# A change to a kernel

A Trainium2 kernel in raw Bass. Each change is traced through the code before it is run; then its result is given, and at the end why.

## The inputs

From the reference program:

~~~python
D_MODEL = 1024
BATCH = 1
SEQ = 256
DEPTH = 1
CHUNK = 64
N_MEM = 256
SB_HEADS = 8
SB_HEAD_DIM = 64
SB_WIDTH = SB_HEADS * SB_HEAD_DIM
SB_BLOCK = 128
CONV_CH = 256
CONV_WIDTH = 31
SSM_CH = 256
SSM_GROUP = 16
SSM_GROUPS = SSM_CH // SSM_GROUP
SSM_STATE = 64
MIX_WIDTH = SB_WIDTH + CONV_CH + SSM_CH
IN_PROJ = 3 * SB_WIDTH + 2 * CONV_CH + SSM_CH
XA_HEADS = 4
XA_HEAD_DIM = D_MODEL // XA_HEADS
XA_WIDTH = XA_HEADS * XA_HEAD_DIM
FFN_HIDDEN = ((int(math.ceil(8 * D_MODEL / 3)) + 255) // 256) * 256
EPS = 1e-6
DEPTH_2 = 2
GRID_W = 64
QBLOCK = 128
NORM_EPS = 1e-6
ROPE_THETA = 10000.0
NEG_INF = -1e30
MLA_HEADS = 8
MLA_Q_RANK = 384
MLA_KV_RANK = 256
MLA_NOPE = 64
MLA_ROPE = 32
MLA_V = 64
DIL_PAIRS = ((128, 1), (512, 4), (2048, 16))
DIL_HALF = 64
DIL_SLOTS = 4
DIL_GROUPS = len(DIL_PAIRS)
DIL_HEADS = DIL_SLOTS * DIL_GROUPS
DIL_HEAD_DIM = 64
GQA_HEADS = 16
GQA_KV_HEADS = 4
GQA_HEAD_DIM = 64
FFN_HIDDEN_2 = -(-8 * D_MODEL // (3 * 256)) * 256
def setup_inputs(seed=0):
    out = dict(first_inputs(seed))
    for name, value in second_inputs(seed + 1).items():
        if name != "x":
            out[name + "_2"] = value
    return out
def setup_inputs(seed=0):
    import zlib
    import numpy as np
    out = dict(_drawn_inputs(seed))
    spreads = {}
    factors = {'norm_mix_g': 2.799,
     'sb_q_norm_g': 8.0,
     'sb_k_norm_g': 8.0,
     'conv_ln_g': 5.487,
     'conv_ln_b': 5.408,
     'ssm_lam_re': 8.0,
     'branch_norm_g': 3.388,
     'norm_xa_g': 8.0,
     'norm_mem_g': 8.0,
     'xa_q_norm_g': 8.0,
     'xa_k_norm_g': 8.0,
     'norm_ffn_g': 4.391,
     'mix_norm_ab_2': 8.0,
     'mla_q_norm_2': 8.0,
     'mla_kv_norm_2': 8.0,
     'mix_norm_c_2': 8.0,
     'gqa_q_norm_2': 8.0,
     'gqa_k_norm_2': 8.0,
     'ffn_norm_2': 3.854,
     'final_norm_2': 2.837}
    for name, (base, spread) in spreads.items():
        noise = np.random.default_rng([zlib.crc32(name.encode()), seed]).standard_normal(out[name].shape)
        drawn = base * np.exp(spread * noise) if base else spread * noise
        out[name] = __import__('jax').numpy.asarray(drawn.astype(out[name].dtype))
    for name, factor in factors.items():
        out[name] = (out[name] * factor).astype(out[name].dtype)
    return out
~~~

## The kernel

This version passes the check below. Parts that the changes do not touch are left out, as marked.

~~~python
import math
from contextlib import ExitStack
import concourse.bass as bass
from concourse import mybir
F32 = mybir.dt.float32
F32R = mybir.dt.float32r
ALU = mybir.AluOpType
ACT = mybir.ActivationFunctionType
AX = mybir.AxisListType
P = 128
T = 256
TT = T // P
D = 1024
KC = D // P
# ... lines 15 to 18 left out
SLOTS = 3
LN_EXP_TABLES = "natural_log_exp_and_others"
VECTORS = [
# ... lines 22 to 28 left out
ROW = {}
_r = 0
for _n, _k in VECTORS:
    ROW[_n] = _r
    _r += _k
ROWS = _r
# ... lines 35 to 41 left out
        self.pieces = []
# ... lines 43 to 45 left out
        self.bank = {}
# ... lines 47 to 49 left out
        self.tiles = 0
# ... lines 51 to 56 left out
    def tile(self, name, idx, engine, ends=None, bank=None):
        self.tile_no[name, idx] = self.tiles
        self.bank_no[name, idx] = len(self.ring)
        self.bank[name, idx] = len(self.ring) % 4 if bank is None else bank
# ... lines 61 to 95 left out
def make_plan():
# ... lines 97 to 129 left out
    p.tile("lat", 0, "act")
    p.tile("lat", 1, "act", ("ab", "lat", 0))
    p.tile("lat", 2, "act")
    p.tile("lat", 3, "act", ("ab", "lat", 1))
    p.tile("lat", 4, "act")
    p.tile("lat", 5, "dve", ("ab", "lat", 2))
# ... lines 136 to 163 left out
    p.splits = [s for s in p.splits if s[0] < len(p.pieces)]
    p.split_no = {s: n for n, s in enumerate(p.splits)}
# ... lines 166 to 173 stand in the diff
    names += [("xq", h, 1) for h in range(4)]
    names += [("norm", 3, 0), ("norm", 4, 0), ("lat", 0, 2), ("lat", 1, 1), ("norm", 5, 0), ("norm", 6, 0)]
    names += [("g", j, 1) for j in G_ORDER]
    names += [("norm", 7, 0)]
    no, group, at = {}, {}, 0
    for n, (name, idx, k) in enumerate(names):
# ... lines 180 to 230 left out
def build(nc, ins, out, consts, const_at, early_consts):
    plan = make_plan()
    stat_no, group_no = make_stats()
    pieces = plan.pieces
    ctx = ExitStack()
    with ctx:
        def sb(name, shape, dt=F32):
            return ctx.enter_context(nc.sbuf_tensor(name, shape, dt))
        def sem(name):
            return ctx.enter_context(nc.semaphore(name))
        bank = [ctx.enter_context(nc.psum_tensor(f"bank{i}", [P, 512], F32)) for i in range(8)]
# ... lines 242 to 244 left out
        xT = sb("xT", [P, KC, T])
        act_hi = sb("act_hi", [P, KC, T], F32R)
        act_lo = sb("act_lo", [P, KC, T], F32R)
        mem_pair = sb("mem_pair", [P, 2, KC, T], F32R)
        mem_hi, mem_lo = mem_pair[:, 0], mem_pair[:, 1]
        cst = sb("cst", [P, early_consts])
        ones = sb("ones", [P, P])
        negones = sb("negones", [P, P])
        eps = sb("eps", [P, 1])
        col = sb("col", [P, ROWS])
        log_dt = sb("log_dt", [P, 16])
        tap = sb("tap", [P, 62])
        qscale = sb("qscale", [P, 4])
        sq = sb("sq", [P, 2, 512])
        rms = sb("rms", [P, 2, 512])
        hf = sb("hf", [P, 2, 512])
# ... lines 261 to 281 left out
        ident, blocks, negtri, seen = (const(n) for n in ("ident", "blocks", "negtri", "seen"))
# ... lines 283 to 287 left out
        x_tok = room(TT, D, at=0)
        m_tok = room(TT, D)
        rows = room(P, at=after_kv)
        tap_rows = room(P)
# ... lines 292 to 298 left out
        gate = room(2, T)
# ... lines 300 to 309 left out
        o_sb = room(4, T)
# ... lines 311 to 332 left out
        lat = room(6, T, at=0)
# ... lines 334 to 352 left out
        final_gain = room(D)
        y_tok = room(TT, D)
        hid_hi, hid_lo = act_hi[:, 0:2, :], act_lo[:, 0:2, :]
        x_rms = sb("x_rms", [P, T])
        x_eps = sb("x_eps", [P, T])
# ... lines 358 to 366 stand in the diff
        s_split_hi = sem("weights_hi_ready"); s_split_lo = sem("weights_lo_ready")
        tile_done = sem("tile_done")
        ev = {"act": sem("tile_evacuated_act"), "dve": sem("tile_evacuated_dve")}
        act_step = sem("act_step"); dve_step = sem("dve_step"); pool_step = sem("pool_step")
        s_tr = sem("transposed"); s_trev = sem("transposes_evacuated")
        s_sq = sem("squares_ready"); s_ss = sem("squares_summed")
        s_rms = sem("rms_ready")
        s_hf = sem("normed_ready"); s_hhi = sem("act_hi_ready"); s_h = sem("act_ready")
        s_res = sem("residual_ready")
        s_xsq = sem("x_squares_ready"); s_acc = sem("x_squares_added"); s_xss = sem("x_squares_summed")
        s_xhi = sem("x_hi_ready"); s_xlo = sem("x_lo_ready")
        s_colx = sem("x_rms_columns_out"); s_col = sem("x_rms_columns"); s_den = sem("mean_square_ready")
        ev["res"] = s_res
        s_gate_e = sem("gate_exp_ready"); s_gate = sem("gate_scaled"); s_up = sem("up_scaled"); s_hsum = sem("hidden_halves_added"); s_act = sem("gate_activated"); s_ff = sem("hidden_ready")
        s_ffhi = sem("hidden_hi_ready"); s_fflo = sem("hidden_lo_ready")
        s_coef = sem("ssm_coef"); s_angle = sem("ssm_angle")
        s_bc_nat = sem("ssm_matrices_laid"); s_bcT = sem("ssm_matrices_transposed"); s_bc_ev = sem("ssm_matrices_ready")
        s_bu = sem("bu_done"); s_bu_ev = sem("bu_evacuated"); s_bu_free = sem("bu_used")
        s_state = sem("states_ready"); s_yq = sem("ssm_y_done"); s_y = sem("ssm_y_ready")
        s_z = sem("sb_scores"); s_ln = sem("sb_log1p"); s_l = sem("sb_softplus"); s_incl = sem("sb_sums")
        s_w = sem("sb_weights"); s_sbo = sem("sb_out"); s_sbev = sem("sb_out_evacuated")
        s_rotr = sem("rotations_ready"); s_conv_in = sem("conv_in_ready"); s_diag = sem("conv_diagonals_ready")
        s_cv = sem("conv_taps_done"); s_cvp = sem("conv_parts_out"); s_cvs = sem("conv_parts_summed")
        s_cvy = sem("conv_evacuated")
        s_conv = sem("conv_step"); s_conv_pe = sem("conv_products"); s_conv_act = sem("conv_act")
# ... lines 392 to 401 left out
        def ring_bank(name, idx):
            return bank[plan.bank[name, idx]]
        def tile_value(name, idx):
            return plan.tile_no[name, idx] + 1
        def evac_wait(eng, name, idx):
            who, n = plan.evac[name, idx]
            eng.wait_ge(ev[who], n)
        def split_value(g, h):
            return plan.split_no[g, h] + 1
# ... lines 411 to 422 left out
        def half_words(g):
            kc, n = piece_shape(pieces[g]) if not str(pieces[g][0]).startswith("ffn") else (8, 256)
            return kc * n // 2
        def weights(name):
            g = plan.piece_no[name]
            kc, n = piece_shape(name)
            return [w[g % SLOTS][:, 0:kc * n].rearrange("p (c n) -> p c n", c=kc) for w in (whi, wlo)]
        SQ = {k: v for k, v in group_no.items()}
# ... lines 431 to 437 stand in the diff
                                                + [("g", j) for j in G_ORDER])}
        BRANCH_TILES = ((4, 6), (6, 8), (0, 2), (2, 4))
        LAT_TILES = ((0, 2), (2, 3), (3, 5))
        RES = {2: 0, 3: 1, 4: 2, 5: 3, 6: 4, 7: 5}
        XT = {n: KC * k for n, k in RES.items()}
        CONV_CENTRED, CONV_NORMED, CONV_OUT = 1, 2, 3
        SLOT_A, SLOT_B = 0, 1
        NORM_GAIN = {0: ROW["norm_mix_g"], 1: ROW["norm_mem_g"], 2: ROW["norm_xa_g"], 3: ROW["norm_ffn_g"],
                     4: ROW["mix_norm_ab_2"], 5: ROW["ffn_norm_2"], 6: ROW["mix_norm_c_2"],
                     7: ROW["ffn_norm_2"] + 8}
        FFN_WEIGHTS = [(ins["ffn_w_in"][0], ins["ffn_w_out"][0]),
                       (ins["ffn_w_in_2"][0], ins["ffn_w_out_2"][0]),
                       (ins["ffn_w_in_2"][1], ins["ffn_w_out_2"][1])]
        XA_UNITS = [(h, (2 * h, 2 * h + 2)) for h in range(4)]
        MLA_UNITS = [(4 + h // 2, (h // 2, h // 2 + 1)) if h % 2 else None for h in range(8)]
        OHI = {no: no + 1 for no in range(8)} | {("dil", k): 9 + k for k in range(2)} | {no: no + 3 for no in range(8, 16)}
        XA_BANKS = (7, 2, 6, 7)
# ... lines 455 to 461 stand in the diff
            return bank[a % 2 if a < 12 else a % 4]
        def bu_bank(s):
            return {0: 5, 1: 6}.get(s, 4)
        conv_banks = (bank[7], bank[6])
        def lat_flat(a, b):
            return lat[:, a:b, :].rearrange("p c t -> p (c t)")
# ... lines 468 to 474 stand in the diff
                return ev["dve"], plan.evac[name, 2 * idx + 1][1]
            if name == "g":
                return ev["dve"], (plan.evac["gq", 2 * idx + 1] if idx < 4 else plan.evac["gk", 1])[1]
            if name == "ln":
                return s_conv, CONV_NORMED
            if name == "branch":
                return s_hf, HF["branch", 0] + {1: 1, 2: 2, 0: 4}[idx]
            return s_hf, HF["lat", 0] + (2 if idx == 0 else 3)
        block = ctx.enter_context(nc.Block())
        @block.sync
        def _(sp):
            def dst(g, kc, n):
                return raw[g % SLOTS][:, 0:kc * n].rearrange("p (c n) -> p c n", c=kc)
            def slot_free(g):
                if g >= SLOTS:
                    sp.wait_ge(s_split_lo, max(split_value(g - SLOTS, 0), split_value(g - SLOTS, 1)))
# ... lines 491 to 496 left out
            def load(name):
                g = plan.piece_no[name]
                kc, n = piece_shape(name)
                slot_free(g)
                landed = s_landed[g % SLOTS]
                kind, j = name[0], name[-1]
                if kind == "w_in":
                    src = columns(ins["w_in"][0], kc, W_IN[name[1]] + 256 * j, n)
                elif kind == "ab":
                    src = columns(ins["w_in_ab_2"][0], kc, AB[name[1]] + 256 * j, n)
                elif kind == "uq":
                    src = ins["mla_w_uq_2"][0].rearrange("(c p) h d -> p c (h d)", p=P)[:, :, 384 * j:384 * j + n]
                elif kind == "ukv":
                    src = ins["mla_w_ukv_2"][0].rearrange("(c p) h d -> p c (h d)", p=P)
                elif kind == "gq":
                    w = ins["gqa_w_q_2"][0].rearrange("(c p) (h d) -> p c h d", p=P, d=64)
                    for r in range(2):
                        for half in range(2):
                            head = 8 * (j // 2) + 4 * half + 2 * (j % 2) + r
                            sp.dma_start(dst(g, kc, n)[:, :, 128 * r + 64 * half:128 * r + 64 * half + 64],
                                         w[:, :, head, :]).then_inc(landed, 16)
                    return
                elif kind == "gqa_wo":
                    w = ins["gqa_w_o_2"][0].rearrange("(g k r d) n -> k d g r n", g=2, k=2, r=4, d=64)
                    for half in range(2):
                        for pair in range(2):
                            sp.dma_start(dst(g, kc, n)[64 * half:64 * half + 64, 4 * pair:4 * pair + 4, :],
                                         w[half, :, pair, :, 256 * j:256 * j + n]).then_inc(landed, 16)
                    return
                else:
                    src = columns(ins[PLAIN[kind]][0], kc, 256 * j, n)
                sp.dma_start(dst(g, kc, n), src).then_inc(landed, 16)
            def load_ffn(f):
                w_in, w_out = FFN_WEIGHTS[f]
                gates = w_in.rearrange("(c p) n -> p c n", p=P)
                base = plan.ffn_piece[f]
                def chunk(i, steady):
                    for k in range(3):
                        g = base + k
                        if steady:
                            v1 = max(split_value(g + 3, 0), split_value(g + 3, 1))
                            v2 = max(split_value(g + 6, 0), split_value(g + 6, 1))
                            if isinstance(i, int):
                                sp.wait_ge(s_split_lo, max(split_value(g + 3 * i - 3, 0), split_value(g + 3 * i - 3, 1)))
                            else:
                                sp.wait_ge(s_split_lo, (i - 2) * (v2 - v1) + v1)
                        else:
                            slot_free(g)
                        landed = s_landed[g % SLOTS]
                        if k < 2:
                            to = raw[g % SLOTS][:, :].rearrange("p (c h n) -> p c h n", c=KC, h=2)
                            for half in range(2):
                                sp.dma_start(to[:, :, half, :],
                                             gates[:, :, bass.ds(i * 256 + half * HIDDEN + k * 128, 128)]).then_inc(landed, 16)
                        else:
                            to = raw[g % SLOTS][:, :].rearrange("p (j n) -> p j n", j=2)
                            sp.dma_start(to, w_out[bass.ds(i * 256, 256), :].rearrange("(j p) n -> p j n", p=P))\
                              .then_inc(landed, 16)
                chunk(0, False)
# ... lines 556 to 564 stand in the diff
                    for half in range(2):
                        sp.dma_start(rows[r0:r0 + 1, 64 * half:64 * half + 64], v[0:1, :]).then_inc(s_rows, 16)
                else:
                    flat = v if len(v.shape) == 1 else (v.rearrange("a n -> (a n)") if len(v.shape) == 2
# ... lines 569 to 575 stand in the diff
                        done.add(f)
                        load_ffn(f)
                else:
                    load(name)
            by_token = out[0].rearrange("(t p) d -> p t d", p=P)
            sp.wait_ge(s_fine, 2)
            sp.dma_start(by_token[:, 0, :], y_tok[:, 0, :]).then_inc(s_store, 16)
            for half in range(2):
                sp.wait_ge(s_fine, 3 + half)
                at_ = slice(512 * half, 512 * half + 512)
                sp.dma_start(by_token[:, 1, at_], y_tok[:, 1, at_]).then_inc(s_store, 16)
            sp.wait_ge(s_store, 48)
        @block.gpsimd
        def _(pool):
            pool.memset(ones[:], 1.0).then_inc(pool_step, 1)
            pool.memset(negones[:], -1.0).then_inc(pool_step, 1)
# ... lines 592 to 597 stand in the diff
                pool.dma_start(c_raw[:, k, :, :], ins[n][0].rearrange("(a g) h q -> (g h) a q", a=2)).then_inc(s_bc, 16)
            pool.dma_start(pw2, ins["conv_pw2_w"][0].rearrange("(c p) n -> p c n", p=P)).then_inc(s_wsmall, 16)
            pool.dma_start(glu, ins["ssm_glu_w"][0].rearrange("(c p) n -> p c n", p=P)).then_inc(s_wsmall, 16)
            def add_squares(n):
# ... lines 602 to 606 left out
                pool.tensor_tensor(x_sum[:], hf[:, 0, :], hf[:, 1, :], ALU.add).then_inc(s_acc, 1)
                for j in range(2):
                    pool.wait_ge(s_xsq, at_ + 3 + j)
                    pool.wait_ge(s_acc, at_ + 1 + j)
                    pool.tensor_tensor(x_sum[:], x_sum[:], hf[:, j, :], ALU.add).then_inc(s_acc, 1)
# ... lines 612 to 615 left out
            pool.dma_start(late, consts[:, early_consts:]).then_inc(s_late, 16)
            for n in range(4, 8):
                add_squares(n)
            pool.dma_start(final_gain, ins["final_norm_2"].rearrange("(a n) -> a n", a=1).to_broadcast([P, D])).then_inc(s_gain, 16)
        @block.scalar
        def _(act):
# ... lines 622 to 626 left out
            def split(g, h):
                landed, free = split_waits(g, h)
                if free is not None:
                    act.wait_ge(tile_done, free)
                act.wait_ge(s_landed[g % SLOTS], landed)
                n = half_words(g)
                act.activation(whi[g % SLOTS][:, h * n:h * n + n], raw[g % SLOTS][:, h * n:h * n + n], ACT.Copy)\
                   .then_inc(s_split_hi, 1)
            def after(name, idx):
                for g, h in plan.ends[name, idx]:
                    if g < len(pieces):
                        split(g, h)
            def tile_in(name, idx):
                act.wait_ge(tile_done, tile_value(name, idx))
                return ring_bank(name, idx)
# ... lines 642 to 646 left out
            def squares(stat, number, src, width):
                n = SQ[stat] + number
                if n >= 2:
                    act.wait_ge(s_ss, n - 1)
                act.activation(sq[:, n % 2, 0:width], src, ACT.Square).then_inc(s_sq, 1)
            def x_high(n, m):
                g_ = NORM_GAIN[n] + m
                act.wait_ge(s_res, XT[n] + m + 1)
                act.activation(mem_hi[:, m, :], xT[:, m, :], ACT.Copy, scale=col[:, g_:g_ + 1]).then_inc(s_xhi, 1)
            def x_rms_of(n):
# ... lines 657 to 662 left out
                act.activation(r, ss, ACT.Ln, scale=1.0 / D, bias=eps[:, 0:1]).then_inc(s_rms, 1)
                act.wait_ge(s_rms, 2 * k + 1)
                act.activation(x_rms[:], r, ACT.Exp, scale=-0.5).then_inc(s_rms, 1)
            def x_rms_columns(n):
                k = 1 if n == 4 else 2
                act.wait_ge(s_col, k)
                act.activation(x_rms_col[:], bank[3 + 2 * k][:, 0:4].rearrange("p (t k) -> p t k", t=2), ACT.Copy).then_inc(s_colx, 1)
                act.wait_ge(s_colx, k)
            def rms_from(stat, width=T):
                n = stat_no[stat]
                act.wait_ge(s_den, DEN[stat] + 1)
                r = rms[:, n % 2, 0:width]
                act.activation(r, r, ACT.Ln).then_inc(s_rms, 1)
                act.wait_ge(s_rms, 2 * n + 1)
# ... lines 677 to 683 stand in the diff
                    act.wait_ge(*release)
                r = rms[:, n % 2, 0:width]
# ... lines 686 to 724 stand in the diff
                return act.activation(dst, dst, ACT.Exp, scale=-1.0)
# ... lines 726 to 739 stand in the diff
            act.activation(sin_, angle, ACT.Sin).then_inc(s_angle, 1)
            act.activation(half_sin, angle, ACT.Sin, scale=0.5).then_inc(s_angle, 1)
# ... lines 742 to 751 stand in the diff
            act.activation(gate, gate, ACT.Exp, scale=-1.0)
            evacuate("ca", 1, conv_y[:, 1, :])
            def bu_out(s):
                act.wait_ge(s_bu, s + 1)
                if s == 0:
                    act.wait_ge(s_rotr, 2)
                if s >= 2:
                    act.wait_ge(s_bu_free, s // 2)
                act.activation(bu[:, s % 2, :, :], bank[bu_bank(s)][:].rearrange("p (r t) -> p r t", r=2), ACT.Copy)\
                   .then_inc(s_bu_ev, 1)
            def qk_squares(j):
                for k, n in enumerate("qk"):
                    b = tile_in(n, j)
# ... lines 765 to 774 left out
            def conv_part_out():
                act.wait_ge(s_cv, 2)
                act.activation(conv_part, conv_banks[1][:], ACT.Copy).then_inc(s_cvp, 1)
# ... lines 778 to 900 left out
            def attend(first, count, probs_, probsT_, out_units, started=None, ahead=None):
                for i in range(count + 3):
# ... lines 903 to 906 left out
                    if i < count:
# ... lines 908 to 911 left out
                        for t in range(TT):
                            e = act.activation(probs_[:, a % 2, t, :], score_bank(a)[:, t * T:t * T + T], ACT.Exp,
                                               bias=nmax[:, a, t:t + 1], accum_out=rsum[:, a, t:t + 1])
# ... lines 915 to 927 left out
            def unit_out(act, unit, a):
                no, tiles = unit
# ... lines 930 to 995 left out
                b = tile_in("lat", i)
# ... lines 997 to 1070 left out
            def attend_pairs(first, pairs):
                for i in range(pairs + 3):
# ... lines 1073 to 1077 left out
                    for half in range(2):
                        a = first + 2 * i + half
                        if i < pairs:
# ... lines 1081 to 1083 left out
                            for t in range(TT):
                                e = act.activation(gprobs[:, a % 4, t, :], score_bank(a)[:, t * T:t * T + T], ACT.Exp,
                                                   bias=nmax[:, a, t:t + 1], accum_out=rsum[:, a, t:t + 1])
# ... lines 1087 to 1105 left out
            for t in range(TT):
                for half in range(2):
                    act.wait_ge(s_fin, 2 * t + half + 1)
                    act.activation(sq[:, half, :], bank[4 + 2 * t + half][:], ACT.Square,
                                   accum_out=final_sums[:, t, half:half + 1]).then_inc(s_mean, 1)
# ... lines 1111 to 1119 left out
        def _(dve):
# ... lines 1121 to 1127 left out
            def split(g, h):
                dve.wait_ge(s_split_hi, split_value(g, h))
                n = half_words(g)
                at_ = slice(h * n, h * n + n)
                dve.tensor_tensor(wlo[g % SLOTS][:, at_], raw[g % SLOTS][:, at_],
                                  whi[g % SLOTS][:, at_].bitcast(F32), ALU.subtract).then_inc(s_split_lo, 1)
            def after(name, idx):
                for g, h in plan.ends[name, idx]:
                    if g < len(pieces):
                        split(g, h)
            def scaled(dst, src, gain, stat, at_=0):
                r = rms[:, stat % 2, at_:at_ + T]
                return dve.scalar_tensor_tensor(dst, src, gain, r, ALU.mult, ALU.mult)
            def rms_wait(stat):
                dve.wait_ge(s_rms, 2 * stat_no[stat] + 2)
            def lower(hi, lo, k, number, width=512):
                dve.wait_ge(s_hhi, number + 1)
                dve.tensor_tensor(lo, hf[:, k % 2, 0:width], hi.bitcast(F32), ALU.subtract).then_inc(s_h, 1)
            def hf_free(what, k):
# ... lines 1147 to 1177 stand in the diff
            (dt_, lrdt, angle, mag, sin_, half_sin, cos_, ar, ai, den, fr, fi, t0, t1, turns, wr, wi) = \
                (ssm_col[:, k, :] for k in range(17))
            lr = col[:, ROW["ssm_lam_re"]:ROW["ssm_lam_re"] + 8]
            li = col[:, ROW["ssm_lam_im"]:ROW["ssm_lam_im"] + 8]
# ... lines 1182 to 1194 left out
            step(dve.tensor_scalar(t1, t0, 16.0, None, ALU.mult))
# ... lines 1196 to 1198 left out
                step(mul(phase[:, w], x.unsqueeze(2).to_broadcast([P, 8, 16]), steps16))
            reduce(phase, phase_tmp)
# ... lines 1201 to 1215 stand in the diff
            step(mul(t1, li, li))
            step(dve.tensor_tensor(den, t0, t1, ALU.add))
# ... lines 1218 to 1223 left out
            step(mul(fi, ai, lr))
            step(mul(t1, t0, li))
            step(dve.tensor_tensor(fi, fi, t1, ALU.subtract))
            step(mul(fi, fi, den))
            for i in range(2):
                after("ca", i)
            dve.wait_ge(s_bc, 64)
            dve.wait_ge(pool_step, 5)
            frb = fr.unsqueeze(2).to_broadcast([P, 8, 16])
            fib = fi.unsqueeze(2).to_broadcast([P, 8, 16])
            for k, (x0, x1, op) in enumerate(((0, 1, ALU.subtract), (1, 0, ALU.add))):
                a, b = (prod[0][:, 0, 128 * i:128 * i + 128].rearrange("p (s h) -> p s h", s=8) for i in range(2))
# ... lines 1236 to 1245 left out
            dve.wait_ge(ev["act"], plan.evac["ca", 1][1])
            mul(conv_in[:, :, 30:30 + T], conv_y, gate).then_inc(s_conv_in, 1)
# ... lines 1248 to 1251 left out
            def qk_norm(j):
                rms_wait(("qk", j))
                for k, n in enumerate("qk"):
                    gain = qscale[:, 0:1] if k == 0 else col[:, ROW["sb_k_norm_g"]:ROW["sb_k_norm_g"] + 1]
                    scaled(qkn[:, j, k, :], ring_bank(n, j)[:, 0:T], gain, stat_no["qk", j], k * T)\
                        .then_inc(ev["dve"], 1)
# ... lines 1258 to 1536 left out
            def lat_norm(k):
                a, b = LAT_TILES[k]
                stat = ("lat", 0) if k < 2 else ("lat", 1)
# ... lines 1540 to 1552 left out
            dve.wait_ge(tile_done, tile_value("lat", 5))
# ... lines 1554 to 1622 left out
            def g_scaled(i):
# ... lines 1624 to 1626 left out
                gain = qscale[:, 3:4] if j < 4 else col[:, ROW["gqa_k_norm_2"]:ROW["gqa_k_norm_2"] + 1]
# ... lines 1628 to 1682 left out
        def _(pe):
            def three(dst, w, a, start, stop, **kw):
                pe.matmul(dst, w[0], a[0], start=start, stop=False, **kw)
                pe.matmul(dst, w[0], a[1], start=False, stop=False, **kw)
                return pe.matmul(dst, w[1], a[0], start=False, stop=stop, **kw)
# ... lines 1688 to 1695 left out
            def project(name, idx, piece, c0, act=None, rows=P, cols=P, h_first=None, x_first=None, needs=(), hooks={}):
                b = claim(name, idx, piece)
                kc, _ = piece_shape(piece)
                hi, lo = weights(piece)
                a_hi, a_lo = act or (act_hi, act_lo)
                for k in range(kc):
                    if h_first is not None and k % 2 == 0:
                        pe.wait_ge(s_h, h_first + k // 2 + 1)
                    if x_first is not None:
                        pe.wait_ge(s_xlo, XT[x_first] + k + 1)
                    if k in hooks:
                        hooks[k]()
                    for tile, value in needs:
                        if tile == k:
                            pe.wait_ge(s_olo, value)
                    last = three(b[0:cols, 0:T], (hi[:, k, c0:c0 + cols], lo[:, k, c0:c0 + cols]),
                                 (a_hi[:, k, :], a_lo[:, k, :]), k == 0, k == kc - 1)
                last.then_inc(tile_done, 1)
            def project_abreast(n, tiles):
                views = []
                for name, idx, piece, c0 in tiles:
                    b = claim(name, idx, piece)
                    hi, lo = weights(piece)
# ... lines 1719 to 1730 left out
            def project_tokens(name, idx, piece, t, act=None, h_first=None, hooks={}):
                b = claim(name, idx, piece)
                kc, n = piece_shape(piece)
                hi, lo = weights(piece)
# ... lines 1735 to 1742 left out
                last.then_inc(tile_done, 1)
            def plain(dst, w, a, start=True, stop=True):
                return pe.matmul(dst, w, a, start=start, stop=stop, skip_group_check=True)
            def sum_squares(stat, number, dst, tiles, first, last, matrix=None, claimed=False):
# ... lines 1747 to 1749 left out
                if first and number == 0 and k and not claimed:
                    pe.wait_ge(s_rms, 2 * k - 1)
# ... lines 1752 to 1757 left out
            def norm_sums(n, number, dst=None):
                sum_squares(("norm", n), number, dst if dst is not None else bank[4][:, 0:T], 2,
                            number == 0, number == 3)
            def norm_sum(n):
                pe.wait_ge(s_acc, 4 * (n - 2) + 4)
                pe.wait_ge(s_rms, 2 * stat_no["norm", n] - 1)
                plain(bank[5 if n == 6 else 4][:, 0:T], ones[:], x_sum[:, 0:T]).then_inc(s_xss, 1)
# ... lines 1765 to 1803 stand in the diff
                    for a in range(2):
                        pe.transpose(bank[5][:, (2 * k + a) * P:(2 * k + a) * P + P],
                                     b_nat[:, k, 4 * a:4 * a + 4, :].rearrange("p s c -> p (s c)"), ident)
                        last = pe.transpose(bank[6][:, (2 * k + a) * P:(2 * k + a) * P + P],
                                            c_nat[:, k, a, :, :].rearrange("p g q -> p (g q)"), ident)
# ... lines 1809 to 1846 left out
                pe.wait_ge(s_cvp, 1)
                plain(conv_banks[0][:], ident2[:, 32:32 + P], conv_part, False, True).then_inc(s_cvs, 1)
# ... lines 1849 to 1855 stand in the diff
                if j == 1:
                    ssm_matrices()
# ... lines 1858 to 1910 left out
            def side_work(h, slot):
# ... lines 1912 to 1919 left out
                if (h, slot) == (5, SLOT_B):
                    pe.wait_ge(s_wsmall, 32)
                    pe.wait_ge(s_rms, 2 * stat_no["ln", 0] + 1)
# ... lines 1923 to 1931 left out
                if (h, slot) == (7, SLOT_A):
                    pe.wait_ge(s_sq, SQ["branch", 1] + 1)
                    gated(0)
                if (h, slot) == (7, SLOT_B):
                    pe.wait_ge(s_ssm, 1)
                    sum_squares(("branch", 1), 0, bank[4][:, 0:T], 2, True, True)
            scores_of(0)
            for h in range(8):
# ... lines 1940 to 1946 stand in the diff
                kv_tile(2 * h + 1)
                side_work(h, SLOT_B)
# ... lines 1949 to 1954 left out
                if h < 3:
                    pe.wait_ge(s_rms, 2 * stat_no["xk", h] + 1)
# ... lines 1957 to 2302 left out
_INS = [
# ... lines 2304 to 2311 left out
def make_program(nc, shapes):
    table, const_at, early = constant_table()
    ins = {n: nc.dram_tensor(f"in_{n}_dram", shapes[n], F32, kind="ExternalInput").ap() for n in _INS}
    consts = nc.dram_tensor("consts_dram", table.shape, F32, kind="ExternalInput").ap()
# ... lines 2316 to 2328 left out
~~~

## The check

Each version is built for the chip and then run in the instruction-level simulator with its race detector on. The run must end, and the outputs must be finite and agree with the reference within bounds. A version can fail by a data race, a semaphore race, a deadlock, NaN or inf, wrong values, a read of memory that it has not written, or a refusal by the build. The simulator fills memory that was never written with NaN and refuses most reads of bytes that still belong to an earlier tile.

## Change 1, to the kernel above

~~~diff
--- before.py
+++ after.py
@@ -166,8 +166,7 @@
     assert len(p.split_no) == 2 * len(p.pieces)
     return p
 def make_stats():
-    names = [("norm", 0, 4), ("norm", 1, 4)]
-    names += [("qk", j, 1) for j in range(4)]
+    names = [("qk", j, 1) for j in range(4)]
     names += [("xk", h, 1) for h in range(4)]
     names += [("ln", 0, 1), ("branch", 1, 1), ("branch", 2, 1), ("branch", 0, 2)]
     names += [("norm", 2, 0)]
@@ -358,9 +357,15 @@
         x_rms_col = sb("x_rms_col", [P, 2, 2])
         final_sums, final_scale = sb("final_sums", [P, TT, 2]), sb("final_scale", [P, TT, 1])
         x_sum = sb("x_sum", [P, 512])
+        tok_sums, tok_scale = sb("tok_sums", [P, 2, TT]), sb("tok_scale", [P, 2, TT])
+        mix_gain = sb("mix_gain", [P, KC])
         nmax = sb("nmax", [P, 32, 2])
         rsum = sb("rsum", [P, 32, 2])
-        s_x = sem("x_landed"); s_mem = sem("mem_landed"); s_cst = sem("consts_landed")
+        s_x = [sem(f"x_landed{t}") for t in range(TT)]; s_mem = sem("mem_landed"); s_cst = sem("consts_landed")
+        s_ident = sem("identity_landed"); s_mix = sem("mix_gain_landed")
+        s_toksq = sem("token_squares_summed"); s_tokln = sem("token_mean_log"); s_tokr = sem("token_scale_ready")
+        s_tok = [sem(f"tokens_scaled{t}") for t in range(TT)]
+        s_raw = sem("x_transposes_out"); s_nhi = sem("token_normed_hi"); s_nlo = sem("token_normed_lo")
         s_rows = sem("rows_landed"); s_bc = sem("ssm_matrices_landed"); s_wsmall = sem("small_weights_landed")
         s_late = sem("late_consts_landed")
         s_landed = [sem(f"piece_landed{i}") for i in range(SLOTS)]
@@ -431,7 +436,7 @@
         def split_waits(g, h):
             return dma_count[g], plan.free_at[g - SLOTS, h] if g >= SLOTS else None
         HF, count = {}, 0
-        for what, idx, k in ([("norm", 0, 4), ("norm", 1, 4), ("branch", 0, 4), ("lat", 0, 3)]):
+        for what, idx, k in ([("branch", 0, 4), ("lat", 0, 3)]):
             HF[what, idx] = count
             count += k
         DEN = {stat: k for k, stat in enumerate([("xq", h) for h in range(4)] + [("lat", 0), ("lat", 1)]
@@ -455,7 +460,8 @@
         DIL_BANKS = (2, 7, 0)
         def turned_bank(a):
             return bank[3 + a % 2 if a < 4 else 4 - a % 2]
-        ROW_DMAS = 2 + sum(2 if k == 1 else 1 for _, k in VECTORS)
+        ROW_DMAS = 1 + sum(2 if k == 1 else 1 for _, k in VECTORS)
+        TR_RAW, TR_X, TR_ROWS, TR_MEM = 1, 5, 13, 14
         def score_bank(a):
             if a < 4:
                 return bank[XA_BANKS[a]]
@@ -468,7 +474,7 @@
         def stat_release(n):
             name, idx = next(k for k, v in stat_no.items() if v == n)
             if name == "norm":
-                return (s_hf, HF[name, idx] + 4) if idx < 2 else (s_rms, 2 * n + 2)
+                return s_rms, 2 * n + 2
             if name == "qk":
                 return ev["dve"], plan.evac["k", idx][1]
             if name in ("xk", "xq"):
@@ -556,9 +562,11 @@
                 chunk(1, True)
                 with sp.Fori(2, CHUNKS) as i:
                     chunk(i, True)
-            sp.dma_start(x_tok, ins["x"][0].rearrange("(t p) d -> p t d", p=P)).then_inc(s_x, 16)
-            load(pieces[0])
-            for name, k in VECTORS:
+            for t in range(TT):
+                sp.dma_start(x_tok[:, t, :], ins["x"][0, t * P:t * P + P, :]).then_inc(s_x[t], 16)
+            for g in range(SLOTS):
+                load(pieces[g])
+            for name, k in VECTORS[1:]:
                 r0 = ROW[name]
                 v = ins[name]
                 if k == 1:
@@ -569,7 +577,7 @@
                                                         else v.rearrange("a g q -> (a g q)"))
                     sp.dma_start(rows[r0:r0 + k, :], flat.rearrange("(r p) -> r p", p=P)).then_inc(s_rows, 16)
             done = set()
-            for name in pieces[1:]:
+            for name in pieces[SLOTS:]:
                 if str(name[0]).startswith("ffn"):
                     f = int(name[0][3:])
                     if f not in done:
@@ -592,6 +600,8 @@
             pool.memset(eps[:], EPS).then_inc(pool_step, 1)
             pool.memset(conv_in, 0.0).then_inc(pool_step, 1)
             pool.memset(b_nat, 0.0).then_inc(pool_step, 1)
+            pool.wait_ge(s_x[1], 16)
+            pool.dma_start(m_tok, ins["mem"][0].rearrange("(t p) d -> p t d", p=P)).then_inc(s_mem, 16)
             for k, n in enumerate(("ssm_b_re", "ssm_b_im")):
                 pool.dma_start(b_raw[:, k, :, :], ins[n][0].rearrange("(s g) q h -> (g q) s h", g=2)).then_inc(s_bc, 16)
             for k, n in enumerate(("ssm_c_re", "ssm_c_im")):
@@ -677,7 +687,7 @@
                 act.activation(r, r, ACT.Exp, scale=-0.5).then_inc(s_rms, 1)
             def rms_of(stat, src, count, width=T):
                 n = stat_no[stat]
-                groups = {"norm": 4, "branch": 2 if stat[1] == 0 else 1, "lat": 2 if stat[1] == 0 else 1}.get(stat[0], 1)
+                groups = {"branch": 2 if stat[1] == 0 else 1, "lat": 2 if stat[1] == 0 else 1}.get(stat[0], 1)
                 act.wait_ge(s_ss, SQ[stat] + groups)
                 if n >= 2:
                     release = stat_release(n - 2)
@@ -686,39 +696,42 @@
                 act.activation(r, src, ACT.Ln, scale=1.0 / count, bias=eps[:, 0:1]).then_inc(s_rms, 1)
                 act.wait_ge(s_rms, 2 * n + 1)
                 act.activation(r, r, ACT.Exp, scale=-0.5).then_inc(s_rms, 1)
-            def norm_hi(n):
-                hi = (act_hi, mem_hi)[n]
-                for j in range(4):
-                    act.wait_ge(s_hf, HF["norm", n] + j + 1)
-                    act.activation(hi[:, 2 * j:2 * j + 2, :], hf[:, j % 2, :].rearrange("p (c t) -> p c t", c=2),
-                                   ACT.Copy).then_inc(s_hhi, 1)
-            act.dma_start(cst[:], consts[:, 0:early_consts]).then_inc(s_cst, 16)
-            act.dma_start(m_tok, ins["mem"][0].rearrange("(t p) d -> p t d", p=P)).then_inc(s_mem, 16)
+            def token_scale(which, tok, landed):
+                for t in range(TT):
+                    act.wait_ge(*landed[t])
+                    act.activation((rms, o_sb)[t].rearrange("p a n -> p (a n)"), tok[:, t, :], ACT.Square,
+                                   accum_out=tok_sums[:, which, t:t + 1]).then_inc(s_toksq, 1)
+                act.wait_ge(s_toksq, 2 * which + 2)
+                act.activation(tok_scale[:, which, :], tok_sums[:, which, :], ACT.Ln, scale=1.0 / D, bias=eps[:, 0:1])\
+                   .then_inc(s_tokln, 1)
+                act.wait_ge(s_tokln, which + 1)
+                act.activation(tok_scale[:, which, :], tok_scale[:, which, :], ACT.Exp, scale=-0.5).then_inc(s_tokr, 1)
+                act.wait_ge(s_tokr, which + 1)
+            def normed_high(which, c):
+                hi, gain = (act_hi, mem_hi)[which], (mix_gain, col[:, ROW["norm_mem_g"]:ROW["norm_mem_g"] + KC])[which]
+                act.wait_ge(s_tr, (TR_X, TR_MEM)[which] + c + 1)
+                act.activation(hi[:, c, :], bank[4 + c // 2][:, (c % 2) * T:(c % 2) * T + T], ACT.Copy,
+                               scale=gain[:, c:c + 1]).then_inc(s_nhi, 1)
+            act.dma_start(rows[0:KC, :], ins["norm_mix_g"].rearrange("a n -> (a n)").rearrange("(r p) -> r p", p=P)).then_inc(s_mix, 16)
+            act.dma_start(cst[:, 0:P], consts[:, 0:P]).then_inc(s_ident, 16)
+            act.dma_start(cst[:, P:], consts[:, P:early_consts]).then_inc(s_cst, 16)
             act.dma_start(tap_rows[0:62, :], ins["conv_dw_w"][0].rearrange("j (c p) -> (j c) p", p=P)).then_inc(s_rows, 16)
             act.dma_start(log_dt[:], ins["ssm_log_dt"][0:1, :].to_broadcast([P, 16])).then_inc(s_rows, 16)
             act.preload_act_table_set(LN_EXP_TABLES)
             act.wait_ge(pool_step, 5)
-            for j in range(4):
-                act.wait_ge(s_tr, j + 1)
-                act.activation(xT[:, 2 * j:2 * j + 2, :], bank[j][:].rearrange("p (c t) -> p c t", c=2), ACT.Copy)\
-                   .then_inc(s_trev, 1)
-            for j in range(4):
-                if j == 0:
-                    act.wait_ge(s_trev, 4)
-                squares(("norm", 0), j, xT[:, 2 * j:2 * j + 2, :].rearrange("p c t -> p (c t)"), 512)
-            split(0, 0)
-            split(0, 1)
-            rms_of(("norm", 0), bank[3][:, 0:T], D)
-            act.wait_ge(s_tr, 9)
-            act.activation(col[:], bank[2][:, 0:ROWS], ACT.Copy).then_inc(s_trev, 1)
-            act.activation(tap[:], bank[2][:, T:T + 62], ACT.Copy).then_inc(s_trev, 1)
-            norm_hi(0)
+            act.wait_ge(s_tr, 1)
+            act.activation(mix_gain[:], bank[4][:, 0:KC], ACT.Copy).then_inc(s_trev, 1)
+            token_scale(0, x_tok, [(s_x[t], 16) for t in range(TT)])
+            act.activation(sq.rearrange("p a n -> p (a n)"), x_tok[:, 1, :], ACT.Copy, scale=tok_scale[:, 0, 1:2])\
+               .then_inc(s_tok[1], 1)
+            act.wait_ge(s_trev, 1)
+            for h in range(2):
+                split(0, h)
+                for c in range(4 * h, 4 * h + 4):
+                    normed_high(0, c)
             for g in range(1, SLOTS):
                 split(g, 0)
                 split(g, 1)
-            for j in range(4):
-                squares(("norm", 1), j, bank[4 + j][:], 512)
-            rms_of(("norm", 1), bank[3][:, T:2 * T], D)
             def sigmoid(x, dst):
                 step(act.activation(dst, x, ACT.Exp, scale=-1.0))
                 step(act.activation(dst, dst, ACT.Ln, bias=1.0))
@@ -726,14 +739,24 @@
             def coef(k):
                 return ssm_col[:, k, :]
             dt_, lrdt, angle, mag, sin_, half_sin = (coef(k) for k in range(6))
-            act.wait_ge(s_trev, 6)
+            act.wait_ge(s_tr, TR_ROWS + 1)
+            act.activation(col[:], bank[3][:, 0:ROWS], ACT.Copy).then_inc(s_trev, 1)
+            act.activation(tap[:], bank[3][:, T:T + 62], ACT.Copy).then_inc(s_trev, 1)
             for g in range(2):
                 rws = slice(64 * g, 64 * g + 64)
                 last = act.activation(dt_[rws], log_dt[rws, :].rearrange("p (s g) -> p s g", g=2)[:, :, g], ACT.Exp)
             last.then_inc(s_angle, 1)
             for i in range(2):
                 evacuate("u", i, u[:, i, :])
-            norm_hi(1)
+            token_scale(1, m_tok, [(s_mem, 16)] * TT)
+            act.activation(m_tok[:, 1, :], m_tok[:, 1, :], ACT.Copy, scale=tok_scale[:, 1, 1:2]).then_inc(s_tok[1], 1)
+            for i in range(2):
+                b = tile_in("cb", i)
+                act.activation(gate[:, i, :], b[:, 0:T], ACT.Exp, scale=-1.0).then_inc(ev["act"], 1)
+                after("cb", i)
+            act.wait_ge(s_trev, 3)
+            for c in range(KC):
+                normed_high(1, c)
             act.wait_ge(s_coef, 1)
             act.activation(mag, lrdt, ACT.Exp).then_inc(s_angle, 1)
             act.wait_ge(s_coef, 2)
@@ -742,10 +765,6 @@
             act.activation(turn_sin, phase, ACT.Sin).then_inc(s_angle, 1)
             act.activation(turn_cos, phase, ACT.Sin, scale=0.5).then_inc(s_angle, 1)
             act.preload_act_table_set(LN_EXP_TABLES)
-            for i in range(2):
-                b = tile_in("cb", i)
-                act.activation(gate[:, i, :], b[:, 0:T], ACT.Exp, scale=-1.0).then_inc(ev["act"], 1)
-                after("cb", i)
             evacuate("ca", 0, conv_y[:, 0, :])
             act.wait_ge(ev["act"], plan.evac["cb", 1][1])
             step(act.activation(gate, gate, ACT.Ln, bias=1.0))
@@ -1147,31 +1166,30 @@
                 done = HF[what] + (k - 1 if k >= 2 else 0)
                 if done:
                     dve.wait_ge(s_h, done)
-            def norm(n, source):
-                hi, lo = ((act_hi, act_lo), (mem_hi, mem_lo))[n]
-                rms_wait(("norm", n))
-                def low(j):
-                    a, b = 2 * j, 2 * j + 2
-                    lower(hi[:, a:b, :].rearrange("p c t -> p (c t)"), lo[:, a:b, :].rearrange("p c t -> p (c t)"),
-                          j, HF["norm", n] + j)
-                for j in range(4):
-                    hf_free(("norm", n), j)
-                    for k in range(2):
-                        last = scaled(hf[:, j % 2, k * T:k * T + T], source(2 * j + k),
-                                      col[:, NORM_GAIN[n] + 2 * j + k:NORM_GAIN[n] + 2 * j + k + 1], stat_no["norm", n])
-                    last.then_inc(s_hf, 1)
-                    if j:
-                        low(j - 1)
-                low(3)
-            def x_tile(c):
-                return xT[:, c, :]
-            split(0, 0)
-            split(0, 1)
-            dve.wait_ge(s_trev, 6)
-            norm(0, x_tile)
+            def normed_low(which, c):
+                hi, lo = ((act_hi, act_lo), (mem_hi, mem_lo))[which]
+                gain = (mix_gain, col[:, ROW["norm_mem_g"]:ROW["norm_mem_g"] + KC])[which]
+                dve.wait_ge(s_nhi, KC * which + c + 1)
+                dve.scalar_tensor_tensor(lo[:, c, :], bank[4 + c // 2][:, (c % 2) * T:(c % 2) * T + T], gain[:, c:c + 1],
+                                         hi[:, c, :].bitcast(F32), ALU.mult, ALU.subtract).then_inc(s_nlo, 1)
+            def raw_out(j):
+                dve.wait_ge(s_tr, TR_RAW + j + 1)
+                dve.tensor_copy(xT[:, 2 * j:2 * j + 2, :], bank[j][:].rearrange("p (c t) -> p c t", c=2)).then_inc(s_raw, 1)
+            raw_out(0)
+            raw_out(1)
+            dve.wait_ge(s_tokr, 1)
+            dve.tensor_scalar(hf.rearrange("p a n -> p (a n)"), x_tok[:, 0, :], tok_scale[:, 0, 0:1], None, ALU.mult)\
+               .then_inc(s_tok[0], 1)
+            for h in range(2):
+                split(0, h)
+                for c in range(4 * h, 4 * h + 4):
+                    normed_low(0, c)
+            raw_out(2)
+            raw_out(3)
             for g in range(1, SLOTS):
                 split(g, 0)
                 split(g, 1)
+            dve.wait_ge(s_trev, 3)
             for at_, name, factor, width in ((0, "sb_q_norm_g", 0.125, 1), (1, "xa_q_norm_g", 1 / 16, 2),
                                              (3, "gqa_q_norm_2", 0.125, 1)):
                 step(dve.tensor_scalar(qscale[:, at_:at_ + width], col[:, ROW[name]:ROW[name] + width], factor, None, ALU.mult))
@@ -1201,15 +1219,18 @@
             dve.tensor_scalar(phase, phase, BOUND, -BOUND, ALU.min, ALU.max).then_inc(s_coef, 1)
             for i in range(2):
                 after("u", i)
-            norm(1, lambda c: bank[4 + c // 2][:, (c % 2) * T:(c % 2) * T + T])
+            dve.wait_ge(s_tokr, 2)
+            dve.tensor_scalar(m_tok[:, 0, :], m_tok[:, 0, :], tok_scale[:, 1, 0:1], None, ALU.mult).then_inc(s_tok[0], 1)
+            for i in range(2):
+                after("cb", i)
+            for c in range(KC):
+                normed_low(1, c)
             dve.wait_ge(s_angle, 6)
             step(mul(turn_cos, turn_cos, turn_cos))
             dve.tensor_scalar(turn_cos, turn_cos, -2.0, 1.0, ALU.mult, ALU.add)
             step(mul(t0, half_sin, half_sin))
             dve.tensor_scalar(cos_, t0, -2.0, 1.0, ALU.mult, ALU.add).then_inc(s_coef, 1)
             dve.wait_ge(s_coef, 3)
-            for i in range(2):
-                after("cb", i)
             step(mul(ar, mag, cos_))
             step(mul(ai, mag, sin_))
             step(mul(t0, lr, lr))
@@ -1765,39 +1786,50 @@
             def keep_clock(count, b=7):
                 for _ in range(count):
                     plain(bank[b][:, 0:P], ones[:], ones[:])
+            def token_transposes(tok, which):
+                for t in range(TT):
+                    pe.wait_ge(s_tok[t], which + 1)
+                for c in range(KC):
+                    for t in range(TT):
+                        last = pe.transpose(bank[4 + c // 2][:, (c % 2) * T + t * P:(c % 2) * T + t * P + P],
+                                            tok[t][:, c * P:c * P + P], ident)
+                    last.then_inc(s_tr, 1)
+            pe.wait_ge(s_ident, 16)
+            pe.wait_ge(s_mix, 16)
+            pe.transpose(bank[4][:, 0:KC], rows[0:KC, :], ident[0:KC, 0:KC]).then_inc(s_tr, 1)
+            for t in range(TT):
+                pe.wait_ge(s_x[t], 16)
+                for c in range(KC):
+                    last = pe.transpose(bank[c // 2][:, (c % 2) * T + t * P:(c % 2) * T + t * P + P],
+                                        x_tok[:, t, c * P:c * P + P], ident)
+                    if t == TT - 1 and c % 2:
+                        last.then_inc(s_tr, 1)
+            pe.wait_ge(s_trev, 1)
+            token_transposes([x.rearrange("p a n -> p (a n)") for x in (hf, sq)], 0)
+            pe.wait_ge(pool_step, 5)
+            pe.wait_ge(s_raw, 2)
+            for c in range(KC):
+                if c % 4 == 0:
+                    pe.wait_ge(s_split_lo, split_value(0, c // 4))
+                pe.wait_ge(s_nlo, c + 1)
+                w = [x[:, c, :] for x in weights(("w_in", "u", 0))]
+                for i in range(2):
+                    last = three(ring_bank("u", i)[:, 0:T], [x[:, P * i:P * i + P] for x in w],
+                                 (act_hi[:, c, :], act_lo[:, c, :]), c == 0, c == KC - 1)
+                    if c == KC - 1:
+                        last.then_inc(tile_done, 1)
+            pe.wait_ge(s_raw, 4)
             pe.wait_ge(s_cst, 16)
-            pe.wait_ge(s_x, 16)
-            for j in range(4):
-                for i in range(2):
-                    for t in range(TT):
-                        c = 2 * j + i
-                        last = pe.transpose(bank[j][:, i * T + t * P:i * T + t * P + P], x_tok[:, t, c * P:c * P + P], ident)
-                last.then_inc(s_tr, 1)
-            pe.wait_ge(s_mem, 16)
-            for j in range(4):
-                for i in range(2):
-                    for t in range(TT):
-                        c = 2 * j + i
-                        last = pe.transpose(bank[4 + j][:, i * T + t * P:i * T + t * P + P], m_tok[:, t, c * P:c * P + P], ident)
-                last.then_inc(s_tr, 1)
-            pe.wait_ge(pool_step, 5)
-            pe.wait_ge(s_trev, 4)
-            for j in range(4):
-                norm_sums(0, j, bank[3][:, 0:T])
             pe.wait_ge(s_rows, 16 * ROW_DMAS)
-            pe.transpose(bank[2][:, 0:ROWS], rows[0:ROWS, :], ident[0:ROWS, 0:ROWS])
-            pe.transpose(bank[2][:, T:T + 62], tap_rows[0:62, :], ident[0:62, 0:62]).then_inc(s_tr, 1)
-            for i in range(2):
-                project("u", i, ("w_in", "u", 0), P * i, h_first=HF["norm", 0] if i == 0 else None)
-                if i == 0:
-                    for j in range(4):
-                        norm_sums(1, j, bank[3][:, T:2 * T])
-            pe.wait_ge(s_trev, 6)
+            pe.transpose(bank[3][:, 0:ROWS], rows[0:ROWS, :], ident[0:ROWS, 0:ROWS])
+            pe.transpose(bank[3][:, T:T + 62], tap_rows[0:62, :], ident[0:62, 0:62]).then_inc(s_tr, 1)
             for n in ("cb", "ca"):
                 for i in range(2):
                     if (n, i) == ("cb", 1):
-                        pe.wait_ge(s_rms, 4)
+                        pe.wait_ge(s_trev, 3)
                     project(n, i, ("w_in", n, 0), P * i)
+                if n == "cb":
+                    token_transposes([m_tok[:, t, :] for t in range(TT)], 1)
             def ssm_matrices():
                 pe.wait_ge(s_bc_nat, 1)
                 for k in range(2):
@@ -1849,7 +1881,7 @@
             for j in range(4):
                 project("q", j, ("w_in", "q", j // 2), P * (j % 2))
                 if j == 1:
-                    pe.wait_ge(s_hf, HF["norm", 1] + 4)
+                    pe.wait_ge(s_nlo, 2 * KC)
                 if j:
                     sum_squares(("qk", j - 1), 0, bank[4][:], 2, True, True, blocks)
                 project("k", j, ("w_in", "k", j // 2), P * (j % 2))
@@ -1940,7 +1972,7 @@
                 if h < 7:
                     scores_of(h + 1)
                 if h == 0:
-                    pe.wait_ge(s_h, HF["norm", 1] + 4)
+                    pe.wait_ge(s_nlo, 2 * KC)
                 kv_tile(2 * h)
                 side_work(h, SLOT_A)
                 sums_of(h)
~~~

### Trace

1. Hunks in order.
- `make_stats`, `HF`, `stat_release`, `rms_of`: norms 0 and 1 leave the tables; `stat_no`, `SQ` and `HF` start at ("qk", 0) and ("branch", 0).
- New SBUF `tok_sums`, `tok_scale`, `mix_gain`; new semaphores `s_x[t]`, `s_ident`, `s_mix`, `s_toksq`, `s_tokln`, `s_tokr`, `s_tok[t]`, `s_raw`, `s_nhi`, `s_nlo`.
- `ROW_DMAS` drops by one; `TR_RAW, TR_X, TR_ROWS, TR_MEM = 1, 5, 13, 14`.
- SP: x in two DMAs, three pieces early, `VECTORS[1:]`.
- Pool: loads `m_tok`.
- ACT: `token_scale` (dump outputs `rms`, `o_sb`), `normed_high`, `mix_gain`, `sq` as scaled x; `col`/`tap` from bank 3; the "cb" block moves up.
- DVE: `normed_low`, `raw_out`, `hf` as scaled x, `m_tok` scaled in place.
- PE: new transposes into banks 0-7, hand-written "u" tiles, two waits moved to `s_nlo`.

2. `s_tr` values on PE: mix transpose 1; raw x transposes 2-5 (t = 1, c = 1, 3, 5, 7); scaled x 6-13; rows 14; memory 15-22. `raw_out(j)` waits j + 2; `normed_high(0, c)` waits 6 + c; the `col` copy waits 14; `normed_high(1, c)` waits 15 + c. All match.

3. `ROW_DMAS`. Before: `tap_rows`, `log_dt` and all vectors made 2 + sum. Now the first vector, loaded as `rows[0:KC, :]` and so one DMA, counts on `s_mix`: 1 + sum. The removed `act.wait_ge(s_trev, 6)` also covered the `log_dt` landing through PE. Its replacement `act.wait_ge(s_tr, TR_ROWS + 1)` follows `pe.wait_ge(s_rows, 16 * ROW_DMAS)`, so `dt_` still reads landed data.

4. `s_trev`: `mix_gain` 1, `col` 2, `tap` 3. Bank 4 is rewritten after `pe.wait_ge(s_trev, 1)`; ACT reads `mix_gain` after `act.wait_ge(s_trev, 1)`; DVE reads it after `s_nhi`. `col` readers wait for 3 on both engines.

5. Banks 0-3 at the start. The "u" tiles need banks 0 and 1 freed: `pe.wait_ge(s_raw, 2)` does that, if the ring starts at bank 0 (plan lines left out). Banks 2 and 3 are freed by `pe.wait_ge(s_raw, 4)`, ahead of the rows transpose and ("cb", 0). ("cb", 1) on bank 3 waits `s_trev >= 3`. No cycle: `raw_out(2)` comes after `normed_low(0, 7)`, which does not need PE's "u" matmuls.

6. First `token_scale`. The t = 0 Square dumps into `rms`, [P, 1024]; t = 1 into `o_sb`, 4 × 256 = 1024. Ln waits `s_toksq >= 2`, Exp waits `s_tokln >= 1`, and the `sq` copy and the `hf` scaling wait `s_tokr >= 1`. PE waits `s_tok[0] >= 1` and `s_tok[1] >= 1`, one producer each. In the second round the dumps follow the first through the Ln and Exp waits. The room offset of `o_sb` is left out, so overlap with other live rooms cannot be checked.

7. Banks 4-7, scaled x. Chunks 2j and 2j + 1 share bank 4 + j at columns 0:256 and 256:512, all 128 partitions. Does anything keep PE's write of chunk 1 apart from ACT's read of chunk 0? `token_transposes` increments `s_tr` once per c and runs on to c = 1 with no wait. `normed_high(0, 0)` waits only `s_tr >= 6`. The waits just before it are `act.wait_ge(s_trev, 1)` and, in `split(0, 0)`, the landing of piece 0, neither of which involves PE's chunk 1. So ACT's read of `bank[4][:, 0:256]` is unordered with PE's write of `bank[4][:, 256:512]`. The old code incremented once per whole bank (`last.then_inc(s_tr, 1)` after both i). The Trainium skill, "PSUM — Partial Sum Buffer", states that two engines on one bank × quadrant collide even at disjoint columns.

8. Same banks, ACT against DVE. `normed_low(0, 0)` waits `s_nhi >= 1` and reads `bank[4][:, 0:256]`. ACT goes straight on to `normed_high(0, 1)`, which waits `s_tr >= 7` only and reads `bank[4][:, 256:512]`. No wait on `s_nlo` exists on ACT. Both become ready when `normed_high(0, 0)` finishes, so they overlap in time. The same page says a ScalarE read against a VectorE read collides too. The pattern repeats at c = 2/3 (bank 5), 4/5 (bank 6), 6/7 (bank 7), and again for `which` = 1. In the old code `norm` read memory banks only after `rms_wait`, behind all ACT squares of them. Between `raw_out` and PE there is no such overlap: bank j is complete at `s_tr` = j + 2.

9. Memory transposes reuse banks 4-7. PE has waited `s_nlo >= 8` at c = 7 of the "u" loop, and `s_nlo` follows `s_nhi`, so the x reads are complete. `act_hi` is likewise covered through `s_nlo`.

10. Deadlock in the memory round? PE after the "cb" tiles waits `s_tok[t] >= 2`. ACT gives `s_tok[1]` = 2 after evacuating "u" and `s_mem`; DVE gives `s_tok[0]` = 2 after `after("u", i)` and `s_tokr >= 2`. Neither needs "ca". `s_mem` comes from Pool after `s_x[1]`, and Pool's memsets precede it. `normed_high(1, c)` now precedes the "ca" evacuation and needs only `s_tr`. The order of splits stays u, cb, ca on both engines, so `split_value` counts hold. No cycle appears. In-place scaling of `m_tok` follows the Squares through `s_toksq >= 4`.

11. Removed waits on later users of banks 4-7. `pe.wait_ge(s_nlo, 2 * KC)` stands at j = 1, before the first `sum_squares` into bank 4 and before `ssm_matrices()` into banks 5 and 6. `sq` is rewritten by the first qk `squares`, n = 0, without an `s_ss` wait; ACT has passed `s_tr >= 22` by then, beyond the transposes of `sq`. `rms` slot 0 is rewritten by `rms_of(("qk", 0))`, long after `s_toksq >= 4`. Any fixed `s_tr` or `s_trev` value in later code is left out.

12. Operands and values. `normed_low` has one PSUM tensor input, an SBUF pointer scalar and an SBUF tensor from partition 0: legal. The 8 × 8 identity transpose takes `rows[0:KC, :]` to [128, 8]. x · rstd per token, transposed, times the gain per feature equals the old norm. New SBUF is 16 + 16 + 32 bytes per partition.

13. Weighing. Counts, data orderings and values close on the printed lines. What stays open is steps 7 and 8: ACT reading bank 4 while PE may still write its other half, and DVE and ACT reading the two halves of one bank together. These pairs are unordered on every schedule, and the first arises at `normed_high(0, 0)`, early in the run. Step 7 may be hidden in time if piece 0 lands late; step 8 overlaps regardless. The Trainium skill does not say how finely the race detector tracks PSUM, and the bytes are disjoint, so a pass remains possible. The unseen `o_sb` placement is a lesser risk of the same class. The forecast is a PSUM bank conflict reported as a data race.

Verdict before the run: it fails with a data race (chance of passing: 30 in 100).

### Result

The version failed with a data race.

~~~text
PsumBankConflict: PSUM bank conflict (core 0): Activation READ(bank4) and the earlier PE WRITE(bank4) both use PSUM bank 4, partitions 0-31, and nothing orders them: the earlier instruction is PE instruction #21 and engine Activation is only synchronized with PE instructions through #19.
Prior Instruction I-4005 :  PE Matmult out=[dt.float32@bank4_set+384:[[512, 128], [1, 128]]] in=[dt.float32@cst_set:[[690, 128], [1, 128]], dt.float32@sq_set+128:[[1024, 128], [1, 128]]] start_tensor_calc=True stop_tensor_calc=True is_transpose=True tile_size=(128, 128) tile_position=(0, 0)  update:S[transposed]++1
Current Instruction I-523 : ACT Activation wait:S[transposed]>=6 out=[dt.float32r@act_hi_set:[[2048, 128], [1, 256]]] in=[dt.float32@bank4_set:[[512, 128], [1, 256]], 0, dt.float32@mix_gain_set:[[8, 128], [1, 1]], 0] func=ActivationFunctionType.Copy  update:S[token_normed_hi]++1
~~~

## Trying a fix

Steps 7 and 8 found it: ACT's `S[transposed]>=6` reaches PE #19, while #21 writes `bank4_set+384`, chunk 1. `normed_high` must wait for both chunks of a bank, and `normed_low` for both ACT reads; `c | 1` supplies each, in both rounds.

~~~diff
--- before.py
+++ after.py
@@ -710,5 +710,5 @@
             def normed_high(which, c):
                 hi, gain = (act_hi, mem_hi)[which], (mix_gain, col[:, ROW["norm_mem_g"]:ROW["norm_mem_g"] + KC])[which]
-                act.wait_ge(s_tr, (TR_X, TR_MEM)[which] + c + 1)
+                act.wait_ge(s_tr, (TR_X, TR_MEM)[which] + (c | 1) + 1)
                 act.activation(hi[:, c, :], bank[4 + c // 2][:, (c % 2) * T:(c % 2) * T + T], ACT.Copy,
                                scale=gain[:, c:c + 1]).then_inc(s_nhi, 1)
@@ -1170,5 +1170,5 @@
                 hi, lo = ((act_hi, act_lo), (mem_hi, mem_lo))[which]
                 gain = (mix_gain, col[:, ROW["norm_mem_g"]:ROW["norm_mem_g"] + KC])[which]
-                dve.wait_ge(s_nhi, KC * which + c + 1)
+                dve.wait_ge(s_nhi, KC * which + (c | 1) + 1)
                 dve.scalar_tensor_tensor(lo[:, c, :], bank[4 + c // 2][:, (c % 2) * T:(c % 2) * T + T], gain[:, c:c + 1],
                                          hi[:, c, :].bitcast(F32), ALU.mult, ALU.subtract).then_inc(s_nlo, 1)
~~~

ACT now enters each bank after PE's second chunk, and DVE after ACT's second read; ACT then moves to another bank. Waits reach at most 13 and 22 on `s_tr`, 8 and 16 on `s_nhi`, all supplied. PE's `token_transposes` runs through all eight chunks of a round with no wait between them, and `normed_high` waits only for `s_tr`, so no cycle appears. The remaining risk is a fault the first one hid, such as the placement of `o_sb` or `gate` against live rooms, or a fixed count in a left-out line. Chance of passing: 68 in 100.

The patched version passed the check.

The pass confirms that the two `(c | 1)` waits together let both rounds through; neither was run alone, and the patched version was not run on a chip. The patch cures the fault without undoing the change. It gives up overlap inside a bank: ACT's even chunk beside PE's odd transposes, and DVE's even chunk beside ACT's odd one. The forecast's doubt about `o_sb`, `gate` and later counts brought no failure.

## Why change 1 failed

The deciding rule is on the Trainium skill's page "PSUM — Partial Sum Buffer": engines must be kept apart by bank × quadrant, since disjoint columns collide too. It gives such collisions status 1004 and wrong data for readers, so a chip run could go wrong wherever the two accesses overlap in time (not run). Before the change, one `s_tr` increment followed all four transposes of a bank, and DVE's `norm` read stood behind `rms_wait`.

The trace in hindsight. Step 7 decided it. Step 8's "so they overlap in time" and step 13's "step 8 overlaps regardless" say more than the lines show: DVE runs its own `split(0, 0)` before `normed_low(0, 0)`, so only the missing order between the two reads is certain. The result settles the doubt in step 13: the detector tracks PSUM by bank and partition range, reports disjoint columns, and reported step 7's pair although PE's write had come earlier in the run. Step 8's pair was not reached in the failing run; the patched version orders it through `s_nhi`. Step 5 assumed that the ring starts at bank 0, and steps 6 and 11 left the `o_sb` offset and later fixed counts to left-out lines; the patched version passed with all of these as they were.

To carry over. When a change packs several chunks into one PSUM bank and signals each chunk separately, check that no engine reads or writes one chunk while another engine can still read or write a different chunk of the same bank and quadrant; disjoint columns do not separate them.
